# A change to a kernel

A Trainium2 kernel in Tile. Each change is traced through the code before it is run; then its result is given, and at the end why.

## The inputs

From the reference program:

~~~python
D_MODEL = 1024
BATCH = 1
SEQ = 1024
DEPTH = 2
N_EVEN = (DEPTH + 1) // 2
N_ODD = DEPTH // 2
QBLK = 128
EPS = 1e-6
MASK_VALUE = -1e30
A_WIDTH = D_MODEL // 2
A_HEAD_DIM = 64
A_HEADS = A_WIDTH // (2 * A_HEAD_DIM)
B_WIDTH = D_MODEL - A_WIDTH
POOL_WINDOWS = (2, 4, 8, 16)
B_GROUPS = len(POOL_WINDOWS)
B_GROUP_DIM = B_WIDTH // B_GROUPS
AB_IN = 3 * A_WIDTH + B_WIDTH
C_HEAD_DIM = 64
C_Q_HEADS = D_MODEL // C_HEAD_DIM
C_KV_HEADS = 2
C_GROUP = C_Q_HEADS // C_KV_HEADS
C_WINDOW = 128
C_IN = (C_Q_HEADS + 2 * C_KV_HEADS) * C_HEAD_DIM
D_FF = 2816
CONV_W = 3
kernel_name = "hybrid_diffattn_pool_swa_sink_convffn"
_drawn_inputs = setup_inputs
def setup_inputs(seed: int = 0) -> dict:
    key = jax.random.key(seed)
    ks = jax.random.split(key, 24)
    f32 = jnp.float32
    nrm = lambda k, shape, s: jax.random.normal(k, shape, f32) * s
    return {
        "x": nrm(ks[0], (BATCH, SEQ, D_MODEL), 1.0),
        "ab_norm": 1.0 + nrm(ks[1], (N_EVEN, D_MODEL), 0.02),
        "ab_w_in": nrm(ks[2], (N_EVEN, D_MODEL, AB_IN), D_MODEL ** -0.5),
        "a_q_norm": 1.0 + nrm(ks[3], (N_EVEN, A_HEAD_DIM), 0.02),
        "a_k_norm": 1.0 + nrm(ks[4], (N_EVEN, A_HEAD_DIM), 0.02),
        "a_lambda": nrm(ks[5], (N_EVEN, 4, A_HEAD_DIM), 0.1),
        "a_sub_norm": 1.0 + nrm(ks[6], (N_EVEN, 2 * A_HEAD_DIM), 0.02),
        "b_w_group": nrm(ks[7], (N_EVEN, B_GROUPS, B_GROUP_DIM, B_GROUP_DIM), B_GROUP_DIM ** -0.5),
        "b_scale": 1.0 + nrm(ks[8], (N_EVEN, B_WIDTH), 0.1),
        "ab_w_out": nrm(ks[9], (N_EVEN, A_WIDTH + B_WIDTH, D_MODEL), (A_WIDTH + B_WIDTH) ** -0.5),
        "c_norm": 1.0 + nrm(ks[10], (N_ODD, D_MODEL), 0.02),
        "c_w_in": nrm(ks[11], (N_ODD, D_MODEL, C_IN), D_MODEL ** -0.5),
        "c_q_norm": 1.0 + nrm(ks[12], (N_ODD, C_HEAD_DIM), 0.02),
        "c_k_norm": 1.0 + nrm(ks[13], (N_ODD, C_HEAD_DIM), 0.02),
        "c_sinks": nrm(ks[14], (N_ODD, C_Q_HEADS), 0.5),
        "c_w_out": nrm(ks[15], (N_ODD, C_Q_HEADS * C_HEAD_DIM, D_MODEL), (C_Q_HEADS * C_HEAD_DIM) ** -0.5),
        "f_norm": 1.0 + nrm(ks[16], (DEPTH, D_MODEL), 0.02),
        "f_w_up": nrm(ks[17], (DEPTH, D_MODEL, 2 * D_FF), D_MODEL ** -0.5),
        "f_conv": nrm(ks[18], (DEPTH, CONV_W, 2 * D_FF), CONV_W ** -0.5),
        "f_conv_b": nrm(ks[19], (DEPTH, 2 * D_FF), 0.02),
        "f_w_down": nrm(ks[20], (DEPTH, D_FF, D_MODEL), D_FF ** -0.5),
    }
def setup_inputs(seed=0):
    import zlib
    import numpy as np
    out = dict(_drawn_inputs(seed))
    spreads = {}
    factors = {'a_q_norm': 5.07,
     'a_k_norm': 6.421,
     'a_sub_norm': 5.006,
     'c_norm': 8.0,
     'c_q_norm': 8.0,
     'c_k_norm': 8.0,
     'f_norm': 3.395,
     'f_conv_b': 3.419,
     'c_sinks': 64.0}
    for name, (base, spread) in spreads.items():
        noise = np.random.default_rng([zlib.crc32(name.encode()), seed]).standard_normal(out[name].shape)
        drawn = base * np.exp(spread * noise) if base else spread * noise
        out[name] = __import__('jax').numpy.asarray(drawn.astype(out[name].dtype))
    for name, factor in factors.items():
        out[name] = (out[name] * factor).astype(out[name].dtype)
    return out
~~~

## The kernel

This version passes the check below.

~~~python
import math
from contextlib import ExitStack
import numpy as np
import concourse.bacc as _bacc
import concourse.bass as bass
import concourse.tile as tile
from concourse import mybir
from concourse.bass_utils import run_bass_kernel_spmd as _run
from concourse._compat import with_exitstack
F32 = mybir.dt.float32
F32R = mybir.dt.float32r
I32 = mybir.dt.int32
AF = mybir.ActivationFunctionType
ALU = mybir.AluOpType
AX = mybir.AxisListType
P = 128
D = 1024
S = 1024
ND = D // P
NB = S // P
HALF = 512
NF = 22
EPS = 1e-6
BIG = 1e30
AH = 4
LAM_INIT = 0.8 - 0.6 * math.exp(-0.3 * 0)
WINDOWS = (2, 4, 8, 16)
NG = 4
PAR_NORM = 0
PAR_AQ, PAR_AK, PAR_SUB, PAR_CQ, PAR_CK = 32, 33, 34, 35, 36
PAR_BS = 37
PAR_SINK = 41
PAR_N = 57
class Trunk:
    def __init__(self, ctx, tc, I, out):
        self.tc, self.nc, self.I, self.out = tc, tc.nc, I, out
        mk = lambda name, bufs, **k: ctx.enter_context(tc.tile_pool(name=name, bufs=bufs, **k))
        self.pc = mk("const", 1)
        self.pa = mk("acts", 1)
        self.pw = mk("weights", 1)
        self.pt = mk("small", 4)
        self.ps = mk("psum", 1, space=bass.MemoryType.PSUM)
        self.pd = mk("spill", 1, space=bass.MemoryType.DRAM)
        self.n = 0
    BUFS = {"x": 8, "xg": 16, "g": 9, "t": 5, "wr": 2, "ws": 8}
    def big(self, tag, dt=F32, shape=(P, 1024)):
        self.n += 1
        return self.pa.tile(list(shape), dt, name=f"{tag}_{self.n}", tag=tag, bufs=self.BUFS[tag])
    def half(self, dt=F32, shape=(P, 512)):
        self.n += 1
        return self.pa.tile(list(shape), dt, name=f"hf_{self.n}", tag="hf", bufs=4)
    def small(self, cols, tag, dt=F32, bufs=2):
        self.n += 1
        return self.pt.tile([P, cols], dt, name=f"{tag}_{self.n}", tag=tag, bufs=bufs)
    BANKS = {"s": 3, "q": 3, "d": 2}
    def bank(self, tag="q"):
        self.n += 1
        return self.ps.tile([P, 512], F32, name=f"ps{tag}_{self.n}", tag="ps" + tag, bufs=self.BANKS[tag])
    def mm3(self, out, pairs):
        k = 0
        n = 3 * len(pairs)
        for (ah, al), (bh, bl) in pairs:
            for a, b in ((ah, bh), (ah, bl), (al, bh)):
                self.nc.tensor.matmul(out, a, b, start=(k == 0), stop=(k == n - 1))
                k += 1
    def urgent(self):
        return self.tc.high_priority(offset=4000)
    def split(self, raw, hi, lo, eng=None):
        nc = self.nc
        nc.scalar.activation(hi, raw, AF.Copy)
        (eng or nc.vector).tensor_tensor(out=lo, in0=raw, in1=hi.bitcast(F32), op=ALU.subtract)
    def weave(self, main, side, rate):
        credit = 0.0
        for cost in main:
            credit += cost * rate
            while credit > 0:
                step = next(side, None)
                if step is None:
                    break
                credit -= step
    @staticmethod
    def drain(gen):
        for _ in gen:
            pass
    def load_split(self, src, tag="ws", shape=(P, 1024)):
        nc = self.nc
        raw = self.big("wr", F32, shape)
        nc.sync.dma_start(raw[:], src)
        hi = self.big(tag, F32R, shape)
        lo = self.big(tag, F32R, shape)
        with self.urgent():
            self.split(raw[:], hi[:], lo[:], nc.gpsimd)
        return hi, lo
    def rsqrt(self, out, z, cols):
        nc = self.nc
        seed = self.small(cols, "seed", I32, bufs=1)
        nc.vector.tensor_scalar(seed[:], z.bitcast(I32), -0.5, float(0x5F3759DF), ALU.mult, ALU.add)
        zh = self.small(cols, "zh", bufs=1)
        nc.vector.tensor_scalar(zh[:], z, -0.5, None, ALU.mult)
        y = seed[:].bitcast(F32)
        for it in range(3):
            t = self.small(cols, "nt", bufs=1)
            nc.vector.tensor_tensor(out=t[:], in0=y, in1=y, op=ALU.mult)
            nc.vector.tensor_tensor(out=t[:], in0=t[:], in1=zh[:], op=ALU.mult)
            if it < 2:
                yn = self.small(cols, "ny")
                dst = yn[:]
            else:
                dst = out
            nc.vector.scalar_tensor_tensor(
                out=dst, in0=t[:], scalar=1.5, in1=y, op0=ALU.add, op1=ALU.mult)
            y = dst
    def setup(self):
        nc, I = self.nc, self.I
        c = lambda name, cols, dt=F32: self.pc.tile([P, cols], dt, name=name, tag=name)
        self.par = c("par", PAR_N)
        nc.sync.dma_start(self.par[:], I["params"])
        self.idn = c("idn", P)
        nc.sync.dma_start(self.idn[:], I["ident"])
        self.cnt = c("cnt", 16)
        nc.sync.dma_start(self.cnt[:], I["counts"])
        nc.vector.reciprocal(self.cnt[:], self.cnt[:])
        self.gq = c("gq", 2)
        nc.vector.tensor_scalar(self.gq[:, 0:1], self.par[:, PAR_AQ:PAR_AQ + 1], -0.125, None, ALU.mult)
        nc.vector.tensor_scalar(self.gq[:, 1:2], self.par[:, PAR_CQ:PAR_CQ + 1], -0.125, None, ALU.mult)
        self.subg = c("subg", 1)
        nc.vector.tensor_scalar(
            self.subg[:], self.par[:, PAR_SUB:PAR_SUB + 1], 1.0 - LAM_INIT, None, ALU.mult)
        self.nsink = c("nsink", 16)
        nc.vector.tensor_scalar(
            self.nsink[:], self.par[:, PAR_SINK:PAR_SINK + 16], -1.0, None, ALU.mult)
        lam = self.half()
        nc.sync.dma_start(lam[:, :256], I["lam"])
        lp = lam[:, :256].rearrange("p (a b d) -> p a b d", a=2, b=2)
        pv = lam[:, 256:384].rearrange("p (a d) -> p a d", a=2)
        nc.vector.tensor_tensor(out=pv, in0=lp[:, :, 0, :], in1=lp[:, :, 1, :], op=ALU.mult)
        ls = c("lamsum", 2)
        nc.vector.tensor_reduce(ls[:], pv, axis=AX.X, op=ALU.add)
        le = c("lamexp", 2)
        nc.scalar.activation(le[:], ls[:], AF.Exp)
        self.neglam = c("neglam", 1)
        nc.vector.scalar_tensor_tensor(
            out=self.neglam[:], in0=le[:, 1:2], scalar=LAM_INIT, in1=le[:, 0:1],
            op0=ALU.subtract, op1=ALU.subtract)
    def norm_begin(self, idx):
        self.nidx = idx
        self.nxg = [(self.big("xg", F32R), self.big("xg", F32R)) for _ in range(ND)]
        self.nacc = [None, None]
        self.nr = self.small(NB, "r", bufs=2)
        self.nrbc = self.big("rbc")
    BUFS["rbc"] = 1
    def norm_feed(self, d, h, x):
        nc = self.nc
        sl = slice(h * HALF, (h + 1) * HALF)
        g = self.par[:, PAR_NORM + 8 * self.nidx + d:PAR_NORM + 8 * self.nidx + d + 1]
        hi, lo = self.nxg[d]
        nc.scalar.activation(hi[:, sl], x, AF.Copy, scale=g)
        nc.vector.scalar_tensor_tensor(
            out=lo[:, sl], in0=x, scalar=g, in1=hi[:, sl].bitcast(F32), op0=ALU.mult, op1=ALU.subtract)
        sq = self.half()
        nc.scalar.activation(sq[:], x, AF.Square)
        if d == 0:
            self.nacc[h] = sq
        else:
            acc = self.nacc[h]
            nc.gpsimd.tensor_tensor(out=acc[:], in0=acc[:], in1=sq[:], op=ALU.add)
    def norm_stats(self, h):
        nc = self.nc
        acc = self.nacc[h]
        pt = self.bank()
        for b in range(4):
            nc.tensor.transpose(pt[:, b * P:(b + 1) * P], acc[:, b * P:(b + 1) * P], self.idn[:])
        ms = self.small(4, "ms")
        nc.vector.tensor_reduce(ms[:], pt[:].rearrange("p (b f) -> p b f", b=4), axis=AX.X, op=ALU.add)
        z = self.small(4, "z")
        nc.vector.tensor_scalar(z[:], ms[:], 1.0 / D, EPS, ALU.mult, ALU.add)
        r = self.nr[:, 4 * h:4 * h + 4]
        self.rsqrt(r, z[:], 4)
        pb = self.bank()
        for b in range(4):
            nc.tensor.matmul(
                pb[:, b * P:(b + 1) * P],
                self.nr[:, 4 * h + b:4 * h + b + 1].to_broadcast([P, P]), self.idn[:],
                start=True, stop=True)
        nc.scalar.activation(self.nrbc[:, h * HALF:(h + 1) * HALF], pb[:], AF.Copy)
    def norm_done(self):
        return self.nxg, self.nr, self.nrbc
    def contract(self, ws, gs, x, after=None):
        nc = self.nc
        order = [(d, h) for d in range(ND) for h in range(2)]
        if after is not None:
            order = [(d, h) for h in range(2) for d in range(ND)]
        for d, h in order:
                yield 0.65 * len(ws)
                po = self.bank("dq"[d % 2])
                self.mm3(po[:], [((wh[:, d * P:(d + 1) * P], wl[:, d * P:(d + 1) * P]), g(h))
                                 for (wh, wl), g in zip(ws, gs)])
                xs = x[d][:, h * HALF:(h + 1) * HALF]
                with self.urgent():
                    nc.vector.tensor_tensor(out=xs, in0=po[:], in1=xs, op=ALU.add)
                if after is not None:
                    after(d, h, xs)
                    if d == ND - 1:
                        after(None, h, None)
    def ffn(self, layer, x, norm, after, begin=lambda: None):
        nc, I = self.nc, self.I
        xg, r, rbc = norm
        self.n += 1
        conv = self.pc.tile([P, 8 * NF], F32, name=f"conv_{self.n}", tag="conv", bufs=1)
        nc.sync.dma_start(conv[:], I["conv"][layer])
        def up_weights(i):
            return [self.load_split(I["w_up"][layer, 2 * i + k]) for k in range(2)]
        def convolve(ps, f):
            cw = lambda k: conv[:, 4 * f + k:4 * f + k + 1]
            hr = self.big("t")
            for h in range(2):
                sl = slice(h * HALF, (h + 1) * HALF)
                nc.vector.tensor_tensor(out=hr[:, sl], in0=ps[h][:], in1=rbc[:, sl], op=ALU.mult)
            c = self.big("t")
            nc.scalar.activation(c[:], hr[:], AF.Identity, bias=cw(3), scale=cw(2))
            nc.vector.scalar_tensor_tensor(
                out=c[:, 1:], in0=hr[:, :S - 1], scalar=cw(1), in1=c[:, 1:], op0=ALU.mult, op1=ALU.add)
            nc.vector.scalar_tensor_tensor(
                out=c[:, 2:], in0=hr[:, :S - 2], scalar=cw(0), in1=c[:, 2:], op0=ALU.mult, op1=ALU.add)
            return c
        def up(i, w):
            pss = [[None, None], [None, None]]
            order = [(0, 0), (1, 0), (0, 1), (1, 1)] if i == 0 else [(0, 0), (0, 1), (1, 0), (1, 1)]
            for k, h in order:
                wh, wl = w[k]
                sl = slice(h * HALF, (h + 1) * HALF)
                pss[k][h] = self.bank("s")
                self.mm3(pss[k][h][:], [((wh[:, d * P:(d + 1) * P], wl[:, d * P:(d + 1) * P]),
                                          (xg[d][0][:, sl], xg[d][1][:, sl])) for d in range(ND)])
            cg = convolve(pss[0], 2 * i)
            th = self.big("t")
            nc.scalar.activation(th[:], cg[:], AF.Tanh, scale=0.5)
            nc.vector.scalar_tensor_tensor(
                out=th[:], in0=th[:], scalar=1.0, in1=cg[:], op0=ALU.add, op1=ALU.mult)
            cu = convolve(pss[1], 2 * i + 1)
            nc.vector.scalar_tensor_tensor(
                out=cu[:], in0=th[:], scalar=0.5, in1=cu[:], op0=ALU.mult, op1=ALU.mult)
            gh, gl = self.big("g", F32R), self.big("g", F32R)
            self.split(cu[:], gh[:], gl[:])
            return gh, gl
        def acc(g):
            gh, gl = g
            return lambda h: (gh[:, h * HALF:(h + 1) * HALF], gl[:, h * HALF:(h + 1) * HALF])
        def down_weights(i):
            return [self.load_split(I["w_down"][layer, i + k]) for k in range(2)]
        steps = [("up", 0), ("up", 1)]
        for i in range(0, NF - 4, 2):
            steps += [("up", i + 2), ("down", i), ("up", i + 3)]
        steps += [("up", NF - 2), ("up", NF - 1), ("down", NF - 4), ("down", NF - 2)]
        load = {"up": up_weights, "down": down_weights}
        gs = {}
        w = load["up"](0)
        for n, (kind, i) in enumerate(steps):
            wn = load[steps[n + 1][0]](steps[n + 1][1]) if n + 1 < len(steps) else None
            if kind == "up":
                gs[i] = up(i, w)
            else:
                last = i == NF - 2
                if last:
                    begin()
                self.drain(self.contract(w, [acc(gs[i]), acc(gs[i + 1])], x, after if last else None))
            w = wn
    def in_weights(self, src):
        return [self.load_split(src[k], shape=(P, 4, 256)) for k in range(2)]
    def in_tokens(self, w, xg, b):
        po = self.bank("d")
        out = po[:, 0:256]
        n = 0
        for d in range(ND):
            wh, wl = w[d // 4]
            xh, xl = (t[:, b * P:(b + 1) * P] for t in xg[d])
            for a, m in ((xh, wh), (xh, wl), (xl, wh)):
                self.nc.tensor.matmul(out, a, m[:, d % 4, :], start=(n == 0), stop=(n == 23))
                n += 1
        return out, po[:, 256:]
    def head_stats(self, po, sq, ms, raw):
        nc = self.nc
        with self.urgent():
            nc.scalar.activation(raw, po, AF.Copy)
            nc.scalar.activation(sq, po, AF.Square)
            nc.vector.tensor_reduce(
                ms, sq.rearrange("p (g e) -> p g e", e=64), axis=AX.X, op=ALU.add)
    def head_norm(self, ms, r, k, raws, blocks):
        nc = self.nc
        cols = NB * k
        msv = ms[:].rearrange("p (b k) -> p b k", k=k)
        rb = r[:, :, None].to_broadcast([P, NB, k])
        z = self.small(cols, "hz", bufs=1)
        zv = z[:].rearrange("p (b k) -> p b k", k=k)
        nc.vector.tensor_tensor(out=zv, in0=msv, in1=rb, op=ALU.mult)
        nc.vector.tensor_tensor(out=zv, in0=zv, in1=rb, op=ALU.mult)
        nc.vector.tensor_scalar(z[:], z[:], 1.0 / 64, EPS, ALU.mult, ALU.add)
        R = self.small(cols, "hr", bufs=1)
        self.rsqrt(R[:], z[:], cols)
        Rv = R[:].rearrange("p (b k) -> p b k", k=k)
        nc.vector.tensor_tensor(out=Rv, in0=Rv, in1=rb, op=ALU.mult)
        for i, raw in enumerate(raws):
            v = raw[:].rearrange("p (b k e) -> p b k e", b=blocks, k=k)
            nc.vector.tensor_tensor(
                out=v, in0=v,
                in1=Rv[:, i * blocks:(i + 1) * blocks, :, None].to_broadcast([P, blocks, k, 64]),
                op=ALU.mult)
    def stack_q(self, get, gain, dsts):
        nc = self.nc
        for h in range(2):
            pt = self.bank()
            for b in range(4):
                nc.tensor.transpose(pt[:, b * P:(b + 1) * P], get(4 * h + b), self.idn[:])
            sl = slice(h * HALF, (h + 1) * HALF)
            for m, dst in enumerate(dsts):
                rows, other = slice(m * 64, (m + 1) * 64), slice((1 - m) * 64, (2 - m) * 64)
                nc.scalar.activation(dst[rows, sl], pt[rows, :], AF.Copy, scale=gain[rows, :])
                nc.vector.scalar_tensor_tensor(
                    out=dst[other, sl], in0=pt[rows, :], scalar=gain[rows, :], in1=dst[rows, sl].bitcast(F32),
                    op0=ALU.mult, op1=ALU.subtract)
    def stack_k(self, get, gain, his, lo):
        nc = self.nc
        for h in range(2):
            pt = self.bank()
            for b in range(4):
                nc.tensor.transpose(pt[:, b * P:(b + 1) * P], get(4 * h + b), self.idn[:])
            sl = slice(h * HALF, (h + 1) * HALF)
            for m, hi in enumerate(his):
                rows, other = slice(m * 64, (m + 1) * 64), slice((1 - m) * 64, (2 - m) * 64)
                nc.scalar.activation(hi[rows, sl], pt[rows, :], AF.Copy, scale=gain[rows, :])
                nc.scalar.activation(hi[other, sl], pt[rows, :], AF.Copy, scale=gain[rows, :])
                nc.vector.scalar_tensor_tensor(
                    out=lo[rows, sl], in0=pt[rows, :], scalar=gain[rows, :], in1=hi[rows, sl].bitcast(F32),
                    op0=ALU.mult, op1=ALU.subtract)
    def scores(self, out, m, q, k, qs, ks):
        nc = self.nc
        his, lo = k
        rows = slice(m * 64, (m + 1) * 64)
        nc.tensor.matmul(out, q[:, qs], his[m][:, ks], start=True, stop=False)
        nc.tensor.matmul(out, q[rows, qs], lo[rows, ks], start=False, stop=True)
    def project_qk(self, w, norm, raws):
        xg, r, _ = norm
        raws += [self.big("x"), self.big("x")]
        ms = self.small(NB * 4, "hms", bufs=2)
        for b in range(NB):
            po, sq = self.in_tokens(w, xg, b)
            self.head_stats(po, sq, ms[:, 4 * b:4 * b + 4],
                            raws[b // 4][:, (b % 4) * 256:(b % 4 + 1) * 256])
            if b == NB - 1:
                self.head_norm(ms, r, 4, raws, 4)
            yield 2.6
    def project_v(self, w, norm, raws):
        xg, r, _ = norm
        raws += [self.big("x"), self.big("x")]
        for b in range(NB):
            po, _ = self.in_tokens(w, xg, b)
            with self.urgent():
                self.nc.scalar.activation(
                    raws[b // 4][:, (b % 4) * 256:(b % 4 + 1) * 256], po, AF.Copy, scale=r[:, b:b + 1])
            yield 2.6
    def split_v(self, raws):
        vs = []
        for i in range(4):
            v = self.big("g", F32R, (P, 2, 2, 2, P))
            src = raws[i // 2][:, (i % 2) * 512:(i % 2 + 1) * 512].rearrange("p (b h e) -> p b h e", b=2, h=2)
            for b in range(2):
                hi, lo = v[:, b, :, 0, :], v[:, b, :, 1, :]
                self.split(src[:, b], hi, lo)
            vs.append(v)
        return vs
    def a_attend(self, h, raws, vs, o):
        nc, I = self.nc, self.I
        tab = self.big("t")
        nc.sync.dma_start(tab[:], I["tab_a"][h])
        q = [self.big("g", F32R) for _ in range(2)]
        k = ([self.big("g", F32R) for _ in range(2)], self.big("g", F32R))
        get = lambda o: (lambda b: raws[b // 4][:, (b % 4) * 256 + o:(b % 4) * 256 + o + P])
        self.stack_q(get(0), self.gq[:, 0:1], q)
        self.stack_k(get(P), self.par[:, PAR_AK:PAR_AK + 1], *k)
        yield 8.0
        ms = self.small(NB, "oms")
        r0 = self.small(NB, "r0")
        for j in range(NB):
            n = (j + 1) * P
            l = self.small(2, "l")
            ps = []
            for m in range(2):
                p = self.big("t")
                low = 3e38
                for c in range(0, n, HALF):
                    w = min(HALF, n - c)
                    e = max(w, 256)
                    s = self.bank("s")
                    self.scores(s[:, :e], m, q[m], k, slice(j * P, (j + 1) * P), slice(c, c + e))
                    mn = self.small(1, "mn")
                    nc.vector.tensor_tensor_reduce(
                        out=p[:, c:c + w], in0=s[:, :w], in1=tab[:, S - n + c:S - n + c + w],
                        scale=1.0, scalar=low, op0=ALU.add, op1=ALU.min, accum_out=mn[:])
                    low = mn[:]
                nc.scalar.activation(p[:, :n], p[:, :n], AF.Exp, bias=mn[:], scale=-1.0,
                                     accum_out=l[:, m:m + 1])
                ps.append(p)
                yield 0.3 + 0.14 * (j + 1)
            rl = self.small(2, "rl")
            nc.vector.reciprocal(rl[:], l[:])
            nc.vector.tensor_copy(r0[:, j:j + 1], rl[:, 0:1])
            al = self.small(1, "al")
            nc.vector.scalar_tensor_tensor(
                out=al[:], in0=l[:, 0:1], scalar=self.neglam[:], in1=rl[:, 1:2],
                op0=ALU.mult, op1=ALU.mult)
            at = ps[0]
            nc.vector.scalar_tensor_tensor(
                out=at[:, :n], in0=ps[1][:, :n], scalar=al[:], in1=at[:, :n], op0=ALU.mult, op1=ALU.add)
            po = self.bank()
            for c in range(0, n, HALF):
                w = min(HALF, n - c)
                pt = self.bank()
                for kb in range(w // P):
                    nc.tensor.transpose(
                        pt[:, kb * P:(kb + 1) * P], at[:, c + kb * P:c + (kb + 1) * P], self.idn[:])
                th, tl = self.half(F32R), self.half(F32R)
                self.split(pt[:, :w], th[:, :w], tl[:, :w])
                for kb in range(w // P):
                    b = c // P + kb
                    v = vs[b // 2][:, b % 2, h % 2].rearrange("p t e -> p (t e)")
                    for t, tt in enumerate((th, tl)):
                        nc.tensor.matmul(po[:, :256], tt[:, kb * P:(kb + 1) * P], v,
                                         start=(b == 0 and t == 0), stop=(b == j and t == 1))
            ob = o[:, j * P:(j + 1) * P]
            nc.vector.tensor_reduce(
                ob, po[:, :256].rearrange("p (t e) -> p e t", t=2), axis=AX.X, op=ALU.add)
            nc.scalar.activation(po[:, 256:384], ob, AF.Square, accum_out=ms[:, j:j + 1])
            yield 0.8 + 0.28 * (j + 1)
        z = self.small(NB, "oz")
        nc.vector.tensor_tensor(out=z[:], in0=ms[:], in1=r0[:], op=ALU.mult)
        nc.vector.tensor_tensor(out=z[:], in0=z[:], in1=r0[:], op=ALU.mult)
        nc.vector.tensor_scalar(z[:], z[:], 1.0 / P, EPS, ALU.mult, ALU.add)
        R = self.small(NB, "oR")
        self.rsqrt(R[:], z[:], NB)
        nc.vector.tensor_tensor(out=R[:], in0=R[:], in1=r0[:], op=ALU.mult)
        ov = o[:].rearrange("p (b e) -> p b e", b=NB)
        nc.vector.tensor_tensor(
            out=ov, in0=ov, in1=R[:, :, None].to_broadcast([P, NB, P]), op=ALU.mult)
        for c in range(2):
            pt = self.bank()
            for b in range(4):
                nc.tensor.transpose(pt[:, b * P:(b + 1) * P], ov[:, 4 * c + b, :], self.idn[:])
            nc.scalar.activation(o[:, c * HALF:(c + 1) * HALF], pt[:], AF.Copy, scale=self.subg[:])
        yield 3.0
    def a_pool(self, g, w, wg, norm, dst):
        nc = self.nc
        xg, _, rbc = norm
        wh, wl = w
        u = self.big("x")
        for h in range(2):
            sl = slice(h * HALF, (h + 1) * HALF)
            pu = self.bank("s")
            self.mm3(pu[:], [((wh[:, d * P:(d + 1) * P], wl[:, d * P:(d + 1) * P]),
                              (xg[d][0][:, sl], xg[d][1][:, sl])) for d in range(ND)])
            nc.vector.tensor_tensor(out=u[:, sl], in0=pu[:], in1=rbc[:, sl], op=ALU.mult)
        win = WINDOWS[g]
        s, step = u, 1
        while step < win:
            t = self.big("t")
            nc.vector.tensor_tensor(out=t[:, step:], in0=s[:, step:], in1=s[:, :S - step], op=ALU.add)
            nc.scalar.activation(t[:, :step], s[:, :step], AF.Copy)
            s, step = t, 2 * step
        nc.vector.tensor_tensor(
            out=s[:, :win - 1], in0=s[:, :win - 1], in1=self.cnt[:, :win - 1], op=ALU.mult)
        nc.vector.scalar_tensor_tensor(
            out=s[:, win - 1:], in0=s[:, win - 1:], scalar=1.0 / win, in1=u[:, win - 1:],
            op0=ALU.mult, op1=ALU.subtract)
        nc.vector.tensor_tensor(
            out=s[:, :win - 1], in0=s[:, :win - 1], in1=u[:, :win - 1], op=ALU.subtract)
        ph, pl = self.big("g", F32R), self.big("g", F32R)
        self.split(s[:], ph[:], pl[:])
        m = self.big("t")
        gh, gl = (t[:, g * P:(g + 1) * P] for t in wg)
        for h in range(2):
            sl = slice(h * HALF, (h + 1) * HALF)
            po = self.bank()
            self.mm3(po[:], [((gh, gl), (ph[:, sl], pl[:, sl]))])
            nc.scalar.activation(m[:, sl], po[:], AF.Copy, scale=self.par[:, PAR_BS + g:PAR_BS + g + 1])
        nc.sync.dma_start(dst, m[:])
    def load_x(self, src):
        x = [self.big("x") for _ in range(ND)]
        for h in range(2):
            for d in range(ND):
                sl = slice(h * HALF, (h + 1) * HALF)
                self.nc.sync.dma_start(x[d][:, sl], src[d * P:(d + 1) * P, sl])
        return x
    def halves(self, t):
        hi, lo = t
        return lambda h: (hi[:, h * HALF:(h + 1) * HALF], lo[:, h * HALF:(h + 1) * HALF])
    def split_mix(self, m, tag):
        hi, lo = self.big(tag, F32R), self.big(tag, F32R)
        self.split(m[:], hi[:], lo[:], self.nc.gpsimd)
        return hi, lo
    def layer_a(self, w, norm, bd, after):
        I = self.I
        nc = self.nc
        raw = self.half()
        nc.sync.dma_start(raw[:], I["w_group"])
        wg = (self.half(F32R), self.half(F32R))
        self.split(raw[:], wg[0][:], wg[1][:])
        for g in range(4):
            wn = self.load_split(I["a_u"][g + 1]) if g < 3 else self.in_weights(I["a_qk"][0])
            self.a_pool(g, w, wg, norm, bd[g * P:(g + 1) * P, :])
            w = wn
        qk = [[] for _ in range(AH)]
        va, vb = [], []
        wv = self.in_weights(I["a_v"][0])
        self.drain(self.project_qk(w, norm, qk[0]))
        w = self.in_weights(I["a_qk"][1])
        self.drain(self.project_v(wv, norm, va))
        def dense():
            wn = self.in_weights(I["a_v"][1])
            yield from self.project_qk(w, norm, qk[1])
            w2 = self.in_weights(I["a_qk"][2])
            yield from self.project_v(wn, norm, vb)
            w3 = self.in_weights(I["a_qk"][3])
            yield from self.project_qk(w2, norm, qk[2])
            yield from self.project_qk(w3, norm, qk[3])
        side = dense()
        mixes = []
        vs = self.split_v(va)
        for h in range(AH - 1):
            mixes.append(self.big("x"))
            if h == 2:
                vs = self.split_v(vb)
            self.weave(self.a_attend(h, qk[h], vs, mixes[h]), side, (0.95, 0.95, 0.8)[h])
        self.drain(side)
        def project_out():
            am = [self.split_mix(mixes[i], "xg") for i in range(2)]
            m2.append(self.split_mix(mixes[2], "xg"))
            x.extend(self.load_x(I["xT"]))
            yield from self.contract([self.load_split(I["a_out"][i]) for i in range(2)],
                                     [self.halves(m) for m in am], x)
            for k in (4, 6):
                ws = [self.load_split(I["a_out"][k + i]) for i in range(2)]
                bm = []
                for i in range(2):
                    raw = self.big("wr")
                    nc.sync.dma_start(raw[:], bd[(k - 4 + i) * P:(k - 3 + i) * P, :])
                    bm.append(self.split_mix(raw, "xg"))
                yield from self.contract(ws, [self.halves(m) for m in bm], x)
        x, m2 = [], []
        side = project_out()
        o3 = self.big("rbc")
        self.weave(self.a_attend(3, qk[3], vs, o3), side, 1.3)
        m3 = self.split_mix(o3, "g")
        ws = [self.load_split(I["a_out"][2 + i]) for i in range(2)]
        self.drain(side)
        self.norm_begin(1)
        self.drain(self.contract(ws, [self.halves(m) for m in (m2[0], m3)], x, after))
        return x
    def c_project_kv(self, w, norm):
        nc = self.nc
        xg, r, _ = norm
        raw = self.big("x")
        ms = self.small(NB * 2, "hms", bufs=2)
        vh, vl = self.big("g", F32R), self.big("g", F32R)
        for b in range(NB):
            po, sq = self.in_tokens(w, xg, b)
            sl = slice(b * P, (b + 1) * P)
            self.head_stats(po[:, :P], sq[:, :P], ms[:, 2 * b:2 * b + 2], raw[:, sl])
            nc.scalar.activation(vh[:, sl], po[:, P:], AF.Copy, scale=r[:, b:b + 1])
            nc.vector.scalar_tensor_tensor(
                out=vl[:, sl], in0=po[:, P:], scalar=r[:, b:b + 1], in1=vh[:, sl].bitcast(F32),
                op0=ALU.mult, op1=ALU.subtract)
        self.head_norm(ms, r, 2, [raw], NB)
        k = ([self.big("g", F32R) for _ in range(2)], self.big("g", F32R))
        self.stack_k(lambda b: raw[:, b * P:(b + 1) * P], self.par[:, PAR_CK:PAR_CK + 1], *k)
        return k, (vh, vl)
    def c_attend(self, g, raws, k, v, o):
        nc, I = self.nc, self.I
        tab = self.big("t")
        nc.sync.dma_start(tab[:], I["tab_c"][g])
        tabv = tab[:].rearrange("p (i c) -> p i c", i=4)
        q = [self.big("g", F32R) for _ in range(4)]
        for t in range(2):
            get = lambda b: raws[b // 4][:, (b % 4) * 256 + t * P:(b % 4) * 256 + (t + 1) * P]
            self.stack_q(get, self.gq[:, 1:2], (q[t], q[2 + t]))
        yield 5.0
        for j in range(NB):
            p = self.big("t")
            sv = [self.bank("s") for _ in range(2)]
            pv = p[:].rearrange("p (i c) -> p i c", i=4)
            c0 = 0 if j == 0 else (j - 1) * P
            w = P if j == 0 else 2 * P
            mn = self.small(4, "cmn")
            l = self.small(4, "cl")
            for i in range(4):
                self.scores(sv[i // 2][:, (i % 2) * 256:(i % 2 + 1) * 256], i // 2, q[i], k,
                            slice(j * P, (j + 1) * P), slice(c0, c0 + 256))
                nc.vector.tensor_tensor_reduce(
                    out=pv[:, i, :w], in0=sv[i // 2][:, (i % 2) * 256:(i % 2) * 256 + w], in1=tabv[:, i, 256 - w:], scale=1.0,
                    scalar=self.nsink[:, 4 * g + i:4 * g + i + 1], op0=ALU.add, op1=ALU.min,
                    accum_out=mn[:, i:i + 1])
                nc.scalar.activation(pv[:, i, :w], pv[:, i, :w], AF.Exp, bias=mn[:, i:i + 1],
                                     scale=-1.0, accum_out=l[:, i:i + 1])
            es = self.small(4, "es")
            nc.vector.tensor_tensor(
                out=es[:], in0=mn[:], in1=self.par[:, PAR_SINK + 4 * g:PAR_SINK + 4 * g + 4], op=ALU.add)
            nc.scalar.activation(es[:], es[:], AF.Exp)
            nc.vector.tensor_tensor(out=l[:], in0=l[:], in1=es[:], op=ALU.add)
            rl = self.small(4, "crl")
            nc.vector.reciprocal(rl[:], l[:])
            nc.vector.tensor_tensor(
                out=pv[:, :, :w], in0=pv[:, :, :w],
                in1=rl[:, :, None].to_broadcast([P, 4, w]), op=ALU.mult)
            po = self.bank()
            nk = w // P
            for kv in range(2):
                pt = self.bank()
                for kb in range(nk):
                    for t in range(2):
                        nc.tensor.transpose(
                            pt[:, (2 * kb + t) * P:(2 * kb + t + 1) * P],
                            pv[:, 2 * kv + t, kb * P:(kb + 1) * P], self.idn[:])
                th, tl = self.half(F32R), self.half(F32R)
                self.split(pt[:, :2 * w], th[:, :2 * w], tl[:, :2 * w])
                sl = lambda kb: slice((c0 // P + kb) * P, (c0 // P + kb + 1) * P)
                ts = lambda kb: slice(kb * 256, (kb + 1) * 256)
                self.mm3(po[:, kv * 256:(kv + 1) * 256],
                         [((v[0][:, sl(kb)], v[1][:, sl(kb)]), (th[:, ts(kb)], tl[:, ts(kb)]))
                          for kb in range(nk)])
            oc = slice((j % 4) * P, (j % 4 + 1) * P)
            for kv in range(2):
                rows = slice(64 * kv, 64 * kv + 64)
                nc.scalar.activation(
                    o[j // 4][rows, :, oc],
                    po[rows, kv * 256:(kv + 1) * 256].rearrange("p (t q) -> p t q", t=2), AF.Copy)
            yield 4.0
    def layer_c(self, norm, xd, after):
        I = self.I
        k, v = self.c_project_kv(self.in_weights(I["c_kv"]), norm)
        qs = [[] for _ in range(NG)]
        w0 = self.in_weights(I["c_q"][0])
        self.drain(self.project_qk(w0, norm, qs[0]))
        def dense():
            for g in range(1, NG):
                yield from self.project_qk(self.in_weights(I["c_q"][g]), norm, qs[g])
        shape = (P, 2, HALF)
        def split_o(o, tag):
            hs = []
            for h in range(2):
                hi, lo = self.big(tag, F32R, shape), self.big(tag, F32R, shape)
                self.split(o[h][:], hi[:], lo[:], self.nc.gpsimd)
                hs.append((hi, lo))
            return [(lambda h, t=t: (hs[h][0][:, t, :], hs[h][1][:, t, :])) for t in range(2)]
        side = dense()
        os = []
        for g in range(NG - 1):
            os.append([self.big("x", F32, shape) for _ in range(2)])
            self.weave(self.c_attend(g, qs[g], k, v, os[g]), side, 0.6)
        self.drain(side)
        x, sp = [], []
        def project_out():
            sp.extend(split_o(os[g], "xg") for g in range(NG - 1))
            x.extend(self.load_x(xd))
            for g in range(NG - 1):
                ws = [self.load_split(I["c_out"][2 * g + t]) for t in range(2)]
                yield from self.contract(ws, sp[g], x)
        side = project_out()
        o3 = [self.big("rbc", F32, shape), self.big("t", F32, shape)]
        self.weave(self.c_attend(3, qs[3], k, v, o3), side, 1.5)
        g3 = split_o(o3, "g")
        ws = [self.load_split(I["c_out"][6 + t]) for t in range(2)]
        self.drain(side)
        self.norm_begin(3)
        self.drain(self.contract(ws, g3, x, after))
        return x
    def feed(self, spill=None):
        def after(d, h, xs):
            if d is None:
                self.norm_stats(h)
            else:
                self.norm_feed(d, h, xs)
                if spill is not None:
                    self.nc.sync.dma_start(spill[d * P:(d + 1) * P, h * HALF:(h + 1) * HALF], xs)
        return after
    def run(self):
        w = self.load_split(self.I["a_u"][0])
        self.setup()
        xd = self.pd.tile([D, S], F32, name="xd", tag="xd")
        x = self.load_x(self.I["xT"])
        self.norm_begin(0)
        f = self.feed()
        for h in range(2):
            for d in range(ND):
                f(d, h, x[d][:, h * HALF:(h + 1) * HALF])
            f(None, h, None)
        bd = self.pd.tile([512, S], F32, name="bd", tag="bd")
        x = self.layer_a(w, self.norm_done(), bd, self.feed())
        norm = self.norm_done()
        self.ffn(0, x, norm, self.feed(xd), lambda: self.norm_begin(2))
        x = self.layer_c(self.norm_done(), xd, self.feed())
        norm = self.norm_done()
        def store(d, h, xs):
            if d is not None:
                self.nc.sync.dma_start(
                    self.out[d * P:(d + 1) * P, h * HALF:(h + 1) * HALF], xs)
        self.ffn(1, x, norm, store)
@with_exitstack
def trunk_kernel(ctx: ExitStack, tc: tile.TileContext, I, out):
    Trunk(ctx, tc, I, out).run()
def _constants():
    p = np.arange(P, dtype=np.float64)[:, None]
    tab_a = np.zeros((AH, P, S), np.float32)
    rel = p + (S - P) - np.arange(S)[None, :]
    for h in range(AH):
        slope = 2.0 ** (-8.0 * (h + 1) / AH)
        tab_a[h] = np.where(rel >= 0, slope * rel, BIG)
    rel = P + p - np.arange(2 * P)[None, :]
    valid = (rel >= 0) & (rel < P)
    tab_c = np.zeros((NG, P, 4, 2 * P), np.float32)
    for g in range(NG):
        for i in range(4):
            hd = 8 * (i // 2) + 2 * g + i % 2
            slope = np.float32(2.0 ** (-8.0 * (hd + 1) / 16))
            tab_c[g, :, i] = np.where(valid, slope * rel.astype(np.float32), np.float32(BIG))
    counts = np.tile(np.arange(1, 17, dtype=np.float32)[None], (P, 1))
    return tab_a, tab_c.reshape(NG, P, 1024), counts, np.eye(P, dtype=np.float32)
def kernel(x, ab_norm, ab_w_in, a_q_norm, a_k_norm, a_lambda, a_sub_norm, b_w_group, b_scale,
           ab_w_out, c_norm, c_w_in, c_q_norm, c_k_norm, c_sinks, c_w_out,
           f_norm, f_w_up, f_conv, f_conv_b, f_w_down):
    A = lambda a: np.asarray(a)
    C = np.ascontiguousarray
    x, ab_w_in, c_w_in = A(x), A(ab_w_in), A(c_w_in)
    f_w_up, f_w_down, f_conv, f_conv_b = A(f_w_up), A(f_w_down), A(f_conv), A(f_conv_b)
    cols = lambda v: A(v).reshape(-1, P).T
    twice = lambda v: np.concatenate([A(v).reshape(64, 1)] * 2, axis=0)
    heads = [8 * (i // 2) + 2 * g + i % 2 for g in range(NG) for i in range(4)]
    row = lambda v: np.broadcast_to(A(v).reshape(1, -1), (P, A(v).size))
    params = np.concatenate([
        cols(ab_norm), cols(A(f_norm)[0]), cols(c_norm), cols(A(f_norm)[1]),
        twice(a_q_norm), twice(a_k_norm), cols(a_sub_norm), twice(c_q_norm), twice(c_k_norm),
        cols(b_scale), row(A(c_sinks)[0][heads])], axis=1)
    def chunks(w, n):
        return w.reshape(ND, P, -1, n).transpose(2, 1, 0, 3)
    wa = ab_w_in[0]
    qk = np.concatenate([wa[:, :512].reshape(D, 4, 1, P), wa[:, 512:1024].reshape(D, 4, 1, P)], axis=2)
    a_qk = chunks(qk.reshape(D, 1024), 256).reshape(4, P, 2, 1024).transpose(0, 2, 1, 3)
    a_v = chunks(wa[:, 1024:1536], 256).reshape(2, P, 2, 1024).transpose(0, 2, 1, 3)
    a_u = chunks(wa[:, 1536:], P).reshape(4, P, 1024)
    wc = c_w_in[0]
    order = [hd for g in range(NG) for hd in (2 * g, 8 + 2 * g, 2 * g + 1, 9 + 2 * g)]
    cq = wc[:, :1024].reshape(D, 16, 64)[:, order].reshape(D, 1024)
    c_q = chunks(cq, 256).reshape(4, P, 2, 1024).transpose(0, 2, 1, 3)
    c_kv = chunks(wc[:, 1024:], 256).reshape(P, 2, 1024).transpose(1, 0, 2)
    c_out = A(c_w_out)[0].reshape(16, 64, D)[order].reshape(ND, P, D)
    w_up = np.stack([
        chunks(np.stack([f_w_up[l][:, :NF * P].reshape(D, NF, P),
                         f_w_up[l][:, NF * P:].reshape(D, NF, P)], axis=2).reshape(D, 2 * NF * P), P)
        .reshape(2 * NF, P, 1024) for l in range(2)])
    cw = np.concatenate([f_conv, f_conv_b[:, None, :]], axis=1)
    conv = cw.reshape(2, 4, 2, NF, P).transpose(0, 4, 3, 2, 1).reshape(2, P, NF * 2 * 4)
    tab_a, tab_c, counts, ident = _constants()
    ins = {
        "xT": x[0].T, "params": params, "lam": row(a_lambda), "ident": ident, "counts": counts,
        "tab_a": tab_a, "tab_c": tab_c, "conv": conv,
        "a_qk": a_qk, "a_v": a_v, "a_u": a_u,
        "w_group": A(b_w_group)[0].transpose(1, 0, 2).reshape(P, 512),
        "a_out": A(ab_w_out)[0].reshape(ND, P, D),
        "c_q": c_q, "c_kv": c_kv, "c_out": c_out,
        "w_up": w_up, "w_down": f_w_down.reshape(2, NF, P, D),
    }
    ins = {k: C(v) for k, v in ins.items()}
    nc = _bacc.Bacc("TRN2", target_bir_lowering=False, num_devices=1)
    aps, arrays = {}, []
    for i, (k, v) in enumerate(ins.items()):
        aps[k] = nc.dram_tensor(f"in_{i}_dram", v.shape, mybir.dt.from_np(v.dtype), kind="ExternalInput").ap()
    out = nc.dram_tensor("out_0_dram", (D, S), F32, kind="ExternalOutput").ap()
    with tile.TileContext(nc, schedule_with_timeline_sim=True) as tc:
        trunk_kernel(tc, aps, out)
    nc.finalize()
    r = _run(nc, [{f"in_{i}_dram": v for i, v in enumerate(ins.values())}], core_ids=[0])
    return C(r.results[0]["out_0_dram"].T)[None]
~~~

## The check

Each version is built for the chip and then run in the instruction-level simulator with its race detector on. The run must end, and the outputs must be finite and agree with the reference within bounds. A version can fail by a data race, a semaphore race, a deadlock, NaN or inf, wrong values, a read of memory that it has not written, or a refusal by the build. The simulator fills memory that was never written with NaN and refuses most reads of bytes that still belong to an earlier tile. Tile gives a tile its slot at its first write; tiles of one tag take their slots in the order in which the code first writes them, while other ready work may be reordered; a deadlock over slots is found when the kernel is built.

## Change 1, to the kernel above

~~~diff
--- before.py
+++ after.py
@@ -26,6 +26,8 @@
 LAM_INIT = 0.8 - 0.6 * math.exp(-0.3 * 0)
 WINDOWS = (2, 4, 8, 16)
 NG = 4
+RATES_A = (0.95, 0.95, 0.95, 1.2)
+RATES_C = (0.65, 0.65, 0.65, 1.2)
 PAR_NORM = 0
 PAR_AQ, PAR_AK, PAR_SUB, PAR_CQ, PAR_CK = 32, 33, 34, 35, 36
 PAR_BS = 37
@@ -63,8 +65,8 @@
             for a, b in ((ah, bh), (ah, bl), (al, bh)):
                 self.nc.tensor.matmul(out, a, b, start=(k == 0), stop=(k == n - 1))
                 k += 1
-    def urgent(self):
-        return self.tc.high_priority(offset=4000)
+    def urgent(self, offset=4000):
+        return self.tc.high_priority(offset=offset)
     def split(self, raw, hi, lo, eng=None):
         nc = self.nc
         nc.scalar.activation(hi, raw, AF.Copy)
@@ -521,38 +523,40 @@
             w3 = self.in_weights(I["a_qk"][3])
             yield from self.project_qk(w2, norm, qk[2])
             yield from self.project_qk(w3, norm, qk[3])
-        side = dense()
+        x, am = [], {}
+        def project_out():
+            for i in range(2):
+                am[i] = self.split_mix(mixes[i], "xg")
+            x.extend(self.load_x(I["xT"]))
+            for k in (4, 6, 0):
+                ws = [self.load_split(I["a_out"][k + i]) for i in range(2)]
+                ms = []
+                for i in range(2):
+                    if k == 0:
+                        ms.append(am[i])
+                        continue
+                    raw = self.big("wr")
+                    nc.sync.dma_start(raw[:], bd[(k - 4 + i) * P:(k - 3 + i) * P, :])
+                    ms.append(self.split_mix(raw, "xg"))
+                yield from self.contract(ws, [self.halves(m) for m in ms], x)
+        def chain(*gens):
+            for gen in gens:
+                yield from gen()
+        side = chain(dense, project_out)
         mixes = []
         vs = self.split_v(va)
-        for h in range(AH - 1):
-            mixes.append(self.big("x"))
+        for h in range(AH):
+            mixes.append(self.big("x" if h < AH - 1 else "rbc"))
             if h == 2:
                 vs = self.split_v(vb)
-            self.weave(self.a_attend(h, qk[h], vs, mixes[h]), side, (0.95, 0.95, 0.8)[h])
-        self.drain(side)
-        def project_out():
-            am = [self.split_mix(mixes[i], "xg") for i in range(2)]
-            m2.append(self.split_mix(mixes[2], "xg"))
-            x.extend(self.load_x(I["xT"]))
-            yield from self.contract([self.load_split(I["a_out"][i]) for i in range(2)],
-                                     [self.halves(m) for m in am], x)
-            for k in (4, 6):
-                ws = [self.load_split(I["a_out"][k + i]) for i in range(2)]
-                bm = []
-                for i in range(2):
-                    raw = self.big("wr")
-                    nc.sync.dma_start(raw[:], bd[(k - 4 + i) * P:(k - 3 + i) * P, :])
-                    bm.append(self.split_mix(raw, "xg"))
-                yield from self.contract(ws, [self.halves(m) for m in bm], x)
-        x, m2 = [], []
-        side = project_out()
-        o3 = self.big("rbc")
-        self.weave(self.a_attend(3, qk[3], vs, o3), side, 1.3)
-        m3 = self.split_mix(o3, "g")
+            self.weave(self.a_attend(h, qk[h], vs, mixes[h]), side, RATES_A[h])
+            if h == 2:
+                am[2] = self.split_mix(mixes[2], "xg")
+        am[3] = self.split_mix(mixes[3], "g")
         ws = [self.load_split(I["a_out"][2 + i]) for i in range(2)]
         self.drain(side)
         self.norm_begin(1)
-        self.drain(self.contract(ws, [self.halves(m) for m in (m2[0], m3)], x, after))
+        self.drain(self.contract(ws, [self.halves(am[i]) for i in (2, 3)], x, after))
         return x
     def c_project_kv(self, w, norm):
         nc = self.nc
@@ -649,23 +653,25 @@
                 self.split(o[h][:], hi[:], lo[:], self.nc.gpsimd)
                 hs.append((hi, lo))
             return [(lambda h, t=t: (hs[h][0][:, t, :], hs[h][1][:, t, :])) for t in range(2)]
-        side = dense()
-        os = []
-        for g in range(NG - 1):
-            os.append([self.big("x", F32, shape) for _ in range(2)])
-            self.weave(self.c_attend(g, qs[g], k, v, os[g]), side, 0.6)
-        self.drain(side)
-        x, sp = [], []
+        x, os, sp = [], [], []
         def project_out():
-            sp.extend(split_o(os[g], "xg") for g in range(NG - 1))
+            for g in range(NG - 2):
+                sp.append(split_o(os[g], "xg"))
             x.extend(self.load_x(xd))
             for g in range(NG - 1):
                 ws = [self.load_split(I["c_out"][2 * g + t]) for t in range(2)]
                 yield from self.contract(ws, sp[g], x)
-        side = project_out()
-        o3 = [self.big("rbc", F32, shape), self.big("t", F32, shape)]
-        self.weave(self.c_attend(3, qs[3], k, v, o3), side, 1.5)
-        g3 = split_o(o3, "g")
+        def chain(*gens):
+            for gen in gens:
+                yield from gen()
+        side = chain(dense, project_out)
+        for g in range(NG):
+            last = g == NG - 1
+            os.append([self.big("rbc" if last else "x", F32, shape), self.big("t" if last else "x", F32, shape)])
+            self.weave(self.c_attend(g, qs[g], k, v, os[g]), side, RATES_C[g])
+            if g == NG - 2:
+                sp.append(split_o(os[g], "xg"))
+        g3 = split_o(os[NG - 1], "g")
         ws = [self.load_split(I["c_out"][6 + t]) for t in range(2)]
         self.drain(side)
         self.norm_begin(3)
@@ -673,10 +679,12 @@
         return x
     def feed(self, spill=None):
         def after(d, h, xs):
-            if d is None:
-                self.norm_stats(h)
-            else:
-                self.norm_feed(d, h, xs)
+            with self.urgent(8000):
+                if d is None:
+                    self.norm_stats(h)
+                else:
+                    self.norm_feed(d, h, xs)
+            if d is not None:
                 if spill is not None:
                     self.nc.sync.dma_start(spill[d * P:(d + 1) * P, h * HALF:(h + 1) * HALF], xs)
         return after
~~~

### Trace

1. The hunks, in order.
- Constants `RATES_A`, `RATES_C`: new weave rates.
- `urgent` takes an offset: priority only.
- `layer_a`: `dense` and `project_out` are chained into one `side`; `am[2]` is split after head 2; contraction order becomes 4, 6, 0. Tags "x" (8 slots), "xg" (16), "g" (9), "rbc", "wr", "ws".
- `layer_c`: the same chaining; rates 0.65 and 1.2; `sp[2]` is split after group 2. Tags "x", "xg", "rbc", "t", "g", "wr", "ws".
- `feed`: norm work under `urgent(8000)`; the spill DMA stays outside.

2. `urgent`. It changes scheduling priority and no operand. Dependencies are still tracked by tile access, and first writes within a tag keep code order. Closed.

3. Where `side` stands in `layer_a`. `weave` resets `credit = 0.0` per call. `dense` has 4 × 8 = 32 steps of 2.6: qk[1] 1-8, vb 9-16, qk[2] 17-24, qk[3] 25-32.
Cost of `a_attend`: 8.0, plus 2 × (8 × 0.3 + 0.14 × 36) = 14.88, plus 8 × 0.8 + 0.28 × 36 = 16.48, plus 3.0 = 42.36. At 0.95 this is 40.242, and ceil(40.242 / 2.6) = 16 steps.
Head 0 takes steps 1-16, head 1 takes 17-32. `vb` is filled before `split_v(vb)`, qk[h] before each use. Head 1 ends at credit 40.242 − 41.6 < 0, so no 33rd `next`.

4. Head 2. `mixes[2]` is created, `split_v(vb)` is traced, then `stack_q`/`stack_k` read qk[2] and `yield 8.0` gives credit 7.6. The first `next` ends `dense` and enters `project_out`: split of `mixes[0]`, `mixes[1]` (both complete), then `load_x` writes eight "x" tiles. In the old code `self.drain(side)` kept this load until head 3, after its stacks. Does tag "x" have eight slots here?

5. Census of tag "x" at that point in code order.
- Initial x tiles and the `u` tiles: all readers traced earlier.
- qk[0], qk[1], qk[2]: last read in the stacks of heads 0, 1, 2, all traced. Releasable.
- va, vb: read by `split_v`, traced. Releasable.
- `mixes[0]`, `mixes[1]`: last read by the `split_mix` just before. Releasable.
- qk[3], two tiles: written in steps 25-32, last read in head 3's `stack_q`/`stack_k`. Held.
- `mixes[2]`: no slot yet; its first write is `tensor_reduce(ob, ...)` at j = 0, after the yields of m = 0 and m = 1.
So first-write order in "x" is qk[3] (2), x[0]..x[7], `mixes[2]`.

6. How long the x tiles live. `load_x` writes x[0]..x[7] in its h = 0 pass. They are returned from `layer_a` and updated throughout `ffn(0, ...)`, so none releases within this layer. Slots: 8 − 2 = 6, taken by x[0]..x[5]. x[6] needs a qk[3] tile to release, so head 3's stacks must run.

7. Can head 3's stacks run early, as reordered ready work? They write five "g" tiles (`q` two, `k` three). Tag "g" has 9 slots. Held: the four `vs` tiles from `split_v(vb)`, read until head 3's last matmul, and head 2's five q/k tiles, first written earlier in code order and read by `scores` through j = 7. That makes 9. Head 3's first "g" write needs head 2's `scores` at j = 7, m = 0 to release `q[0]` or `his[0]`.

8. Can head 2's scores run to j = 7 without `mixes[2]`? Follow the resources.
- j = 0: `po = self.bank()` (tag "q", 3 banks) is read only by `tensor_reduce(ob, po...)`, which is the first write of `mixes[2]` and is blocked behind x[6], x[7]. This bank is held.
- j = 1: `pt` is written first, then `po`; second bank held. `pt` cycles through the remainder.
- j = 2: `pt` takes the third bank, is split into `th`, `tl` and releases; `po` takes it. All three held. The odd-d `self.bank("dq"[d % 2])` tiles of `contract` can only tighten this.
- j = 3: `pt` gets no bank, so the transposes of `at = ps[0]` never run and that "t" tile is held.
- Tag "t" has 5 slots: `tab` plus `at` of j = 3, 4, 5, 6 at best, and each j needs two `p` tiles at once. At j = 5: `tab`, at3, at4, two `p` = 5, then `ps[1]` releases. At j = 6: `tab`, at3, at4, at5, `p` of m = 0 = 5; `p` of m = 1 has no slot, and j = 7's `p` comes after it in tag order.
- With no `p`, the `tensor_tensor_reduce` cannot drain the "s" banks. There are 3: j = 6, m = 1 (n = 896) takes two, j = 7, m = 0, c = 0 takes the third, and c = 512 gets none. That matmul reads `q[0]` and `his[0]`, so these never release.
No "g" slot frees.

9. A shorter blockage confirms it. In code order the side's `contract` for k = 4 is interleaved from the first yield: 7.6 credit at 1.3 per step, reaching (d = 6, h) steps 13-14 within the first few j. d = 7 uses a "q" bank whose evacuation reads x[7], and d = 6 uses a "d" bank whose evacuation reads x[6]. Those banks are held too, so head 2 stops sooner than step 8 allows.

10. The cycle. x[6] needs qk[3] released; that needs head 3's stacks; these need "g" slots held by head 2; head 2 cannot finish without `mixes[2]` and PSUM banks; `mixes[2]` is ordered after x[6] and x[7]. Even with qk[3] freed, eight long-lived x tiles fill the tag and `mixes[2]`, first written after them, is a ninth that never gets a slot, because the last `contract` on x reads `am[2]`, which is split from `mixes[2]`. The deadlock holds on every schedule.

11. Tag "xg" in `layer_a`. The 16 norm tiles are last read by `in_tokens` in step 32, already traced. am[0], am[1] take 4, `ms` 4 + 4, am[2] 2: 14 of 16. No shortage.

12. `layer_c`. `dense` has 24 steps. `c_attend` costs 5 + 32 = 37; × 0.65 = 24.05, ceil(24.05 / 2.6) = 10 steps per group. Group 0: 1-10, group 1: 11-20, group 2: 21-24 and then `project_out`. Credit in group 2 grows 3.25, 5.85, 8.45, 11.05 against 10.4 spent, so entry is at the yield after j = 2. There `os[2][0]` is written and live, qs[3] is live, and `load_x` wants eight "x" slots before `os[2][1]` is first written at j = 4. The same shortage, later in the program. `sp[2]`: group 2 has 24.05 − 10.4 = 13.65 credit, 11 steps of 1.3, so `sp[1]` and `sp[2]` are reached in group 3, after the append. No index error.

13. Python-level errors. `mixes` is bound before `project_out` runs; `am[0..3]` exist before use; `ws` loads of tag "ws" come in groups of four tiles in 8 slots. No new operand or engine appears, and no tag grows, so space is unchanged.

14. Weighing. No refusal on operand or space precedes scheduling. The slot cycle on tag "x" in head 2 of `layer_a` is certain, and a second one waits in `layer_c`. The forecast is a deadlock over slots, found when the kernel is built.

Verdict before the run: it deadlocks (chance of passing: 2 in 100).

### Result

The version deadlocked.

~~~text
DeadlockException: Deadlock detected!
Tile conv_2532_13809 (needed by I-13810, InstDMACopy from kernel.py::212) is waiting for a slot of tag 'conv' of pool 'const' (bufs=1); all of that tag's slots are held by conv_1063_4909.
Tile x_600_3211 (needed by I-3219, InstDMACopy from kernel.py::492) is waiting for a slot of tag 'x' of pool 'acts' (bufs=8); all of that tag's slots are held by x_484_2644, x_485_2645, x_594_3205, x_595_3206, x_596_3207, x_597_3208, x_598_3209, x_599_3210.
Tile wr_985_4607 (needed by I-4608, InstDMACopy from kernel.py::90) is waiting for a slot of tag 'wr' of pool 'acts' (bufs=2); all of that tag's slots are held by wr_816_4024, wr_819_4030.
Tile ws_817_4026 (needed by I-4028, InstActivation from kernel.py::72) is waiting for a slot of tag 'ws' of pool 'acts' (bufs=8); all of that tag's slots are held by ws_603_3231, ws_604_3232, ws_606_3237, ws_607_3238, ws_705_3590, ws_706_3591, ws_708_3596, ws_709_3597.
Tile psq_665_3440 (needed by I-3441, InstMatmult from kernel.py::66) is waiting for a slot of tag 'psq' of pool 'psum' (bufs=3); all of that tag's slots are held by psq_631_3324, psq_646_3372, psq_661_3423.
Tile psd_716_3612 (needed by I-3613, InstMatmult from kernel.py::66) is waiting for a slot of tag 'psd' of pool 'psum' (bufs=2); all of that tag's slots are held by psd_680_3497, psd_681_3505.
Tile t_747_3727 (needed by I-3732, InstCustomDveAnt from kernel.py::398) is waiting for a slot of tag 't' of pool 'acts' (bufs=5); all of that tag's slots are held by t_580_3150, t_667_3449, t_683_3514, t_718_3621, t_741_3707.
Tile pss_768_3810 (needed by I-3811, InstMatmult from kernel.py::341) is waiting for a slot of tag 'pss' of pool 'psum' (bufs=3); all of that tag's slots are held by pss_748_3728, pss_750_3733, pss_766_3805.
If the tiles on a line above must be live at the same time, raise bufs= for their tag or give some of them another tag.
  line 783, in kernel: with tile.TileContext(nc, schedule_with_timeline_sim=True) as tc:
~~~

## Why change 1 failed

Another version passed the same check. Against the failing version (the hunks that bear on the fault; one other is left out):

~~~diff
--- before.py
+++ after.py
@@ -26,8 +27,10 @@
 LAM_INIT = 0.8 - 0.6 * math.exp(-0.3 * 0)
 WINDOWS = (2, 4, 8, 16)
 NG = 4
-RATES_A = (0.95, 0.95, 0.95, 1.2)
-RATES_C = (0.65, 0.65, 0.65, 1.2)
+RATES_A = (0.75, 0.75, 0.7, 1.2)
+RATES_C = (0.6, 0.6, 0.65, 1.2)
+SPLIT_A = 20
+SPLIT_C = 7
 PAR_NORM = 0
 PAR_AQ, PAR_AK, PAR_SUB, PAR_CQ, PAR_CK = 32, 33, 34, 35, 36
 PAR_BS = 37
@@ -187,14 +190,14 @@
         nc.scalar.activation(self.nrbc[:, h * HALF:(h + 1) * HALF], pb[:], AF.Copy)
     def norm_done(self):
         return self.nxg, self.nr, self.nrbc
-    def contract(self, ws, gs, x, after=None):
+    def contract(self, ws, gs, x, after=None, banks="dq"):
         nc = self.nc
         order = [(d, h) for d in range(ND) for h in range(2)]
         if after is not None:
             order = [(d, h) for h in range(2) for d in range(ND)]
         for d, h in order:
                 yield 0.65 * len(ws)
-                po = self.bank("dq"[d % 2])
+                po = self.bank(banks[d % len(banks)])
                 self.mm3(po[:], [((wh[:, d * P:(d + 1) * P], wl[:, d * P:(d + 1) * P]), g(h))
                                  for (wh, wl), g in zip(ws, gs)])
                 xs = x[d][:, h * HALF:(h + 1) * HALF]
@@ -538,19 +541,20 @@
                     raw = self.big("wr")
                     nc.sync.dma_start(raw[:], bd[(k - 4 + i) * P:(k - 3 + i) * P, :])
                     ms.append(self.split_mix(raw, "xg"))
-                yield from self.contract(ws, [self.halves(m) for m in ms], x)
-        def chain(*gens):
-            for gen in gens:
-                yield from gen()
-        side = chain(dense, project_out)
+                yield from self.contract(ws, [self.halves(m) for m in ms], x, banks="d")
+        side, out_side = dense(), project_out()
         mixes = []
         vs = self.split_v(va)
         for h in range(AH):
             mixes.append(self.big("x" if h < AH - 1 else "rbc"))
             if h == 2:
                 vs = self.split_v(vb)
-            self.weave(self.a_attend(h, qk[h], vs, mixes[h]), side, RATES_A[h])
+            main = self.a_attend(h, qk[h], vs, mixes[h])
+            self.weave(islice(main, SPLIT_A if h == 2 else None), side, RATES_A[h])
             if h == 2:
+                self.drain(side)
+                side = out_side
+                self.weave(main, side, RATES_A[3])
                 am[2] = self.split_mix(mixes[2], "xg")
         am[3] = self.split_mix(mixes[3], "g")
         ws = [self.load_split(I["a_out"][2 + i]) for i in range(2)]
@@ -660,16 +664,17 @@
             x.extend(self.load_x(xd))
             for g in range(NG - 1):
                 ws = [self.load_split(I["c_out"][2 * g + t]) for t in range(2)]
-                yield from self.contract(ws, sp[g], x)
-        def chain(*gens):
-            for gen in gens:
-                yield from gen()
-        side = chain(dense, project_out)
+                yield from self.contract(ws, sp[g], x, banks="d")
+        side = dense()
         for g in range(NG):
             last = g == NG - 1
             os.append([self.big("rbc" if last else "x", F32, shape), self.big("t" if last else "x", F32, shape)])
-            self.weave(self.c_attend(g, qs[g], k, v, os[g]), side, RATES_C[g])
+            main = self.c_attend(g, qs[g], k, v, os[g])
+            self.weave(islice(main, SPLIT_C if g == NG - 2 else None), side, RATES_C[g])
             if g == NG - 2:
+                self.drain(side)
+                side = project_out()
+                self.weave(main, side, RATES_C[3])
                 sp.append(split_o(os[g], "xg"))
         g3 = split_o(os[NG - 1], "g")
         ws = [self.load_split(I["c_out"][6 + t]) for t in range(2)]
~~~

The rule comes from the check's description and the code: a tile gets its slot at its first write, in code order within a tag, and `BUFS` gives "x" 8 slots.

At rate 0.95, heads 0 and 1 each consume 16 of the 32 steps of `dense`. Head 2's `yield 8.0` therefore enters `project_out`, and `load_x` precedes the first write of `mixes[2]`. Counting `self.n`, x_484 and x_485 are qk[3], x_594 to x_599 are x[0]..x[5], and x_600 (x[6]) waits. `mixes[2]` queues behind it, so `tensor_reduce(ob, ...)` never runs and `po` of j = 0, 1, 2 (psq_631, psq_646, psq_661) holds every "q" bank. Head 3's stacks, which would release qk[3], need such a bank.

In the original, `project_out` began after head 3's stacks, split three mixes first, and `o3` used "rbc".

The repair cures it. `islice(main, SPLIT_A ...)` runs 20 of head 2's 26 yields (to j = 6, m = 0) before `out_side` starts, so `mixes[2]` already owns a slot, which the split into `am[2]` frees. `banks="d"` keeps stalled `contract` steps off the "q" banks; whether it is needed alone is not run. The second fault, in `layer_c`, is removed too: `SPLIT_C = 7` covers j = 0..5, past the first write of `os[2][1]` at j = 4.

On a chip. The build stops while the instructions are being ordered, so no program exists and nothing reaches a chip.

The trace in hindsight. The cause was the real one. Steps 5 and 6 decided it: six free slots, x[6] waiting, as the message shows. Step 8 matches the holders on the "q", "t" and "s" lines tile for tile; the tile waiting on "q" is `contract`'s psq_665, ahead of `pt` of j = 3.

Step 9 is false in "head 2 stops sooner than step 8 allows": it stops exactly at step 8's state, with t_747 (j = 6, m = 1) waiting. "Those banks are held too" holds only for d = 6 (psd_680, psd_681); d = 7 gets no "q" bank, since psq_665 (d = 5) already waits.

Step 7's count of nine "g" tiles is right, but the message lists no "g" wait; the stacks block earlier on a "q" bank. Step 12's fault is not shown by the message.

To carry over. When a change of weave rates or a chaining of generators moves a load of long-lived tiles earlier, compute the yield at which it is traced and list the first-write order of its tag. For any tile first written after the tag is full, at least one of the tiles that fill it must be able to release without that tile.
